# A change to a kernel

A Trainium2 kernel in Tile. Each change is traced through the code before it is run; then its result is given, and at the end why.

## The inputs

From the reference program:

~~~python
D_MODEL = 2048
BATCH = 1
SEQ = 256
DEPTH = 1
N_MEM = 256
MIX_W = D_MODEL // 2
GLA_HEADS = 4
GLA_DV = MIX_W // GLA_HEADS
GLA_DK = GLA_DV // 2
GLA_RANK = 16
GLA_TAU = 16.0
GLA_CHUNK = 64
SB_HEADS = 8
SB_DH = MIX_W // SB_HEADS
SB_BLOCK = 128
MEM_HEADS = 4
MEM_DH = MIX_W // MEM_HEADS
N_BRANCH = 3
D_FF = int(math.ceil(8 * D_MODEL / 3 / 256) * 256)
EPS = 1e-6
SPLIT_SIZES = [
    GLA_HEADS * GLA_DK,
    GLA_HEADS * GLA_DK,
    GLA_HEADS * GLA_DV,
    GLA_HEADS * GLA_DV,
    GLA_RANK,
    SB_HEADS * SB_DH,
    SB_HEADS * SB_DH,
    SB_HEADS * SB_DH,
    MEM_HEADS * MEM_DH,
    N_BRANCH * D_MODEL,
]
IN_W = int(sum(SPLIT_SIZES))
SPLIT_POINTS = [int(p) for p in np.cumsum(SPLIT_SIZES)[:-1]]
kernel_name = "hybrid_gla_stickbreaking_memxattn_gated"
_drawn_inputs = setup_inputs
def setup_inputs(seed: int = 0) -> dict:
    key = jax.random.key(seed)
    ks = jax.random.split(key, 24)
    L, D = DEPTH, D_MODEL
    def w(k, shape, fan_in):
        return jax.random.normal(k, shape, jnp.float32) * (fan_in ** -0.5)
    def gain(k, shape):
        return 1.0 + 0.02 * jax.random.normal(k, shape, jnp.float32)
    return {
        "x": jax.random.normal(ks[0], (BATCH, SEQ, D), jnp.float32),
        "mem": jax.random.normal(ks[1], (BATCH, N_MEM, D), jnp.float32),
        "attn_norm": gain(ks[2], (L, D)),
        "w_in": w(ks[3], (L, D, IN_W), D),
        "gla_w_a2": w(ks[4], (L, GLA_RANK, GLA_HEADS * GLA_DK), GLA_RANK),
        "gla_b_a": 0.1 * jax.random.normal(ks[5], (L, GLA_HEADS * GLA_DK), jnp.float32),
        "gla_out_norm": gain(ks[6], (L, GLA_DV)),
        "w_br_gla": w(ks[7], (L, GLA_HEADS * GLA_DV, D), GLA_HEADS * GLA_DV),
        "sb_q_norm": gain(ks[8], (L, SB_DH)),
        "sb_k_norm": gain(ks[9], (L, SB_DH)),
        "w_br_sb": w(ks[10], (L, SB_HEADS * SB_DH, D), SB_HEADS * SB_DH),
        "mem_norm": gain(ks[11], (L, D)),
        "w_mem_kv": w(ks[12], (L, D, 2 * MEM_HEADS * MEM_DH), D),
        "mem_q_norm": gain(ks[13], (L, MEM_DH)),
        "mem_k_norm": gain(ks[14], (L, MEM_DH)),
        "w_br_mem": w(ks[15], (L, MEM_HEADS * MEM_DH, D), MEM_HEADS * MEM_DH),
        "w_o": w(ks[16], (L, D, D), D),
        "ffn_norm": gain(ks[17], (L, D)),
        "w_gate_up": w(ks[18], (L, D, 2 * D_FF), D),
        "w_down": w(ks[19], (L, D_FF, D), D_FF),
    }
def setup_inputs(seed=0):
    import zlib
    import numpy as np
    out = dict(_drawn_inputs(seed))
    spreads = {}
    factors = {'attn_norm': 3.408,
     'gla_b_a': 4.056,
     'gla_out_norm': 8.0,
     'sb_q_norm': 29.378,
     'sb_k_norm': 25.3,
     'mem_norm': 8.0,
     'mem_q_norm': 8.0,
     'mem_k_norm': 8.0,
     'ffn_norm': 12.112}
    for name, (base, spread) in spreads.items():
        noise = np.random.default_rng([zlib.crc32(name.encode()), seed]).standard_normal(out[name].shape)
        drawn = base * np.exp(spread * noise) if base else spread * noise
        out[name] = __import__('jax').numpy.asarray(drawn.astype(out[name].dtype))
    for name, factor in factors.items():
        out[name] = (out[name] * factor).astype(out[name].dtype)
    return out
~~~

## The kernel

This version passes the check below. Parts that the changes do not touch are left out, as marked.

~~~python
from contextlib import ExitStack
import numpy as np
import concourse.bass as bass
import concourse.tile as tile
from concourse import mybir
from concourse._compat import with_exitstack
F32 = mybir.dt.float32
F32R = mybir.dt.float32r
I32 = mybir.dt.int32
AF = mybir.ActivationFunctionType
ALU = mybir.AluOpType
AX = mybir.AxisListType
P = 128
T = 256
D = 2048
KD = D // P
NB = 512
KG = 4
MIX = 1024
GH, GDK, GDV, GR, GC = 4, 128, 256, 16, 64
SH, SD = 8, 128
MH, MD = 4, 256
FF = 5632
EPS = 1e-6
TAU = 16.0
SP = KG
PAD = 96
A_GA = 3072
O_GQ, O_GK, O_GV, O_GR, O_SQ = 0, 512, 1024, 2048, 3072
O_SK, O_SV, O_MQ, O_G = O_SQ + MIX, O_SQ + 2 * MIX, O_SQ + 3 * MIX, O_SQ + 4 * MIX
VECS = {
# ... lines 32 to 40 left out
C_ID, C_STRICT, C_CAUSAL = 0, P, 2 * P
C_R = 3 * P
R_LATER, R_ONES, R_TRI, R_REST, R_IND = (P * i for i in range(5))
R_W = R_IND + 2
C_W = C_R + R_W
# ... lines 46 to 58 left out
    scale = [1, 1, 1, 1, 1, 1 / TAU, 1 / TAU, 1 / TAU]
    return np.concatenate([b.astype(np.float32) * np.float32(s) for b, s in zip(blocks, scale)], 1)
@with_exitstack
def trunk(ctx: ExitStack, tc: tile.TileContext, a, out):
    nc = tc.nc
    PS = bass.MemoryType.PSUM
    dve, act, pe = nc.vector, nc.scalar, nc.tensor
    const = ctx.enter_context(tc.tile_pool(name="const", bufs=1))
    IT = 2 * NB
    dram = ctx.enter_context(tc.tile_pool(name="dram", bufs=1, space=bass.MemoryType.DRAM))
    free_raw, splits, turn = [], [], [0]
    def widen(name, raw, w, side="right"):
        pool = tc.alloc_tile_pool(name=name, bufs=1, side=side, reuse_waits="tile")
        free_raw.extend([(pool, raw)] * raw)
        splits.extend([(pool, w)] * w)
        return pool
    def narrow(pool):
        for x in (free_raw, splits):
            x[:] = [y for y in x if y[0] is not pool]
        pool.release()
    pad = tc.alloc_tile_pool(name="pad", bufs=1, side="right")
    pad.tile([P, PAD], F32, name="pad")
    ring1 = widen("ring1", 3, 4)
    gog = tc.alloc_tile_pool(name="gog", bufs=2, side="right")
    small = ctx.enter_context(tc.tile_pool(name="small", bufs=2))
    main = ctx.enter_context(tc.tile_pool(name="main", bufs=1))
    xpool = ctx.enter_context(tc.tile_pool(name="xpool", bufs=1))
    fpool = ctx.enter_context(tc.tile_pool(name="fpool", bufs=1))
    ps = ctx.enter_context(tc.tile_pool(name="ps", bufs=4, space=PS))
    def acc():
        return ps.tile([P, NB], F32, tag="acc", name="acc", bufs=4)
    def tmp():
        return ps.tile([P, NB], F32, tag="tmp", name="tmp", bufs=4)
    background, making = [], set()
    def step():
        while background:
            try:
                return next(background[0])
            except StopIteration:
                background.pop(0)
    def flush():
        while background:
            step()
    def pipelined(stages, n, gap, pause=False):
        for r in range(n + gap * (len(stages) - 1)):
            for i in reversed(range(len(stages))):
                j = r - gap * i
                if 0 <= j < n:
                    stages[i](j)
                    yield
            if pause:
                yield
    def split(hi, lo, src, scale=None):
        if scale is None:
            act.copy(hi, src)
            dve.tensor_tensor(lo, src, hi.bitcast(F32), op=ALU.subtract)
        else:
            act.activation(hi, src, AF.Copy, scale=scale)
            dve.scalar_tensor_tensor(lo, src, scale, hi.bitcast(F32), op0=ALU.mult, op1=ALU.subtract)
    def rsqrt_mean(ss, n, width):
        m = small.tile([P, width], F32, name="rs_m", bufs=4)
        dve.tensor_scalar(m[:], ss, 1.0 / n, EPS, op0=ALU.mult, op1=ALU.add)
        h = small.tile([P, width], I32, name="rs_h", bufs=4)
        dve.tensor_scalar(h[:], m[:].bitcast(I32), 1, None, op0=ALU.logical_shift_right)
        yi = small.tile([P, width], I32, name="rs_i", bufs=4)
        dve.tensor_scalar(yi[:], h[:], float(0x5F3759DF), -1.0, op0=ALU.subtract, op1=ALU.mult)
        y = yi[:].bitcast(F32)
        for k in range(4):
            t = small.tile([P, width], F32, name="rs_t", bufs=4)
            dve.scalar_tensor_tensor(t[:], y, -0.5, y, op0=ALU.mult, op1=ALU.mult)
            dve.tensor_tensor(t[:], t[:], m[:], op=ALU.mult)
            yn = small.tile([P, width], F32, name=f"rs_y{k}", bufs=4)
            dve.scalar_tensor_tensor(yn[:], t[:], 1.5, y, op0=ALU.add, op1=ALU.mult)
            y = yn[:]
        return y
    def loads():
        slot = pool, bufs = free_raw.pop(0)
        return pool.tile([P, KG, NB], F32, tag="raw", name="raw", bufs=bufs), lambda: free_raw.append(slot)
    def parts():
        turn[0] += 1
        pool, n = splits[turn[0] % len(splits)]
        return [pool.tile([P, IT], F32R, tag=f"w{x}", name=f"w{x}", bufs=n) for x in "hl"]
    kit, halves = None, []
    def piece():
        if kit is not None:
            return kit.tile([P, NB], F32, tag="cv", name="cv", bufs=8)
        if not halves:
            two = gog.tile([P, 2, NB], F32, name="two", tag="g_og")
            halves.extend([two[:, 1], two[:, 0]])
        return halves.pop()
    def gemm(xs, w, c0, row0=0, first=(), load=nc.sync.dma_start):
        o = [acc() for _ in range(2)]
        nk = len(xs)
        sizes = list(first)
        sizes += [min(KG, nk - k) for k in range(sum(sizes), nk, KG)]
        k0 = 0
        for n in sizes:
            xp = [x() if callable(x) else x for x in xs[k0 : k0 + n]]
            raw, done = loads()
            r0 = row0 + k0
            load(raw[:, :n], w[c0 // NB, :, r0 : r0 + n])
            for g in range(0, n, 2):
                m = min(2, n - g)
                wh, wl = (x[:].rearrange("p (k n) -> p k n", k=2) for x in parts())
                split(wh[:, :m], wl[:, :m], raw[:, g : g + m])
                if g + m == n:
                    done()
                for t in range(2):
                    s = slice(t * P, (t + 1) * P)
                    for j in range(m):
                        xh, xl = xp[g + j]
                        k = k0 + g + j
                        pe.matmul(o[t][:], xh[:, s], wh[:, j], start=k == 0, stop=False)
                        pe.matmul(o[t][:], xh[:, s], wl[:, j], start=False, stop=False)
                        pe.matmul(o[t][:], xl[:, s], wh[:, j], start=False, stop=k == nk - 1)
                step()
            k0 += n
        return o
    def sgemm(xs, forms, w, blks, p, row0=0, late=False, moved=True):
        nk = len(xs)
        o = {(t, j): acc() for t in range(2) for j in range(2)}
        x0, x1 = tmp(), tmp()
        c, q, loaded, begun = {}, {}, {}, set()
        def load(j, k):
            raw, done = loads()
            n = min(KG, nk - k)
            nc.sync.dma_start(raw[:, :n], w[blks[j], :, row0 + k : row0 + k + n])
            return raw, done
        def mm(dst, xp, wh, wl, last):
            xh, xl = xp
            pe.matmul(dst[:], xh, wh, start=id(dst) not in begun, stop=False, skip_group_check=True)
            begun.add(id(dst))
            pe.matmul(dst[:], xh, wl, start=False, stop=False, skip_group_check=True)
            pe.matmul(dst[:], xl, wh, start=False, stop=last, skip_group_check=True)
        def half(raw, g):
            wh, wl = (x[:].rearrange("p (k n) -> p k n", k=2) for x in parts())
            split(wh, wl, raw[:, g : g + 2])
            return wh, wl
        def prod(dst, left, b, last, *sums):
            for g in range(0, p, 2):
                for to, of in sums:
                    x, y = (q[i][0][:, g : g + 2] for i in (to, of))
                    dve.tensor_tensor(x, x, y, op=ALU.add)
                wh, wl = half(q[b][0], g)
                for i in range(2):
                    mm(dst, left[g + i], wh[:, i], wl[:, i], last and g + i == p - 1)
                step()
        def single(h, t):
            return [[x[:, t * P : (t + 1) * P] for x in xs[h * SP + i]] for i in range(SP)]
        def formed(f):
            return [[x[:, f, i] for x in forms] for i in range(SP)]
        def made():
            while id(forms) in making:
                step()
        def put(at, *src):
            if late or at[0]:
                c[at] = piece()
                dst = c[at][:]
            else:
                dst = o[at][:]
                begun.add(id(o[at]))
            if len(src) == 1:
                act.copy(dst, src[0][:])
            else:
                dve.tensor_tensor(dst, src[0][:], src[1][:], op=ALU.subtract)
        def fetch(i, j, k):
            q[i] = load(j, k)
            loaded.update({(j, k + g): (q[i][0], g, None) for g in range(p, SP, 2)})
        def p1():
            fetch(21, 0, SP)
            prod(x0, single(1, 0), 21, False)
            put((0, 0), x0)
        def p2(last):
            fetch(11, 0, 0)
            prod(o[0, 0], single(0, 0), 11, last)
            if moved and not late:
                nc.gpsimd.dma_start(q[11][0][:, :p], q[21][0][:, :p], accum_op=ALU.add)
        def p3(last):
            if 12 not in q:
                fetch(12, 1, 0)
            prod(o[0, 1], formed(0), 12, last)
        def q4(last):
            prod(o[1, 0], single(0, 1), 11, last, *([] if moved and not late else [(11, 21)]))
        def p5():
            fetch(22, 1, SP)
            prod(x1, formed(1), 21, True, (21, 22))
            c["p5"] = piece()
            act.copy(c["p5"][:], x1[:])
        def p6():
            if 12 not in q:
                fetch(12, 1, 0)
            nc.gpsimd.dma_start(q[22][0][:, :p], q[12][0][:, :p], accum_op=ALU.add)
            prod(x0, formed(2), 21, False, (21, 12))
            put((0, 1), c["p5"], x0)
        def p7():
            prod(x0, formed(3), 22, True)
            put((1, 0), x0)
            put((1, 1), c["p5"], x0)
# ... lines 257 to 282 left out
        for n, (what, *args) in enumerate(seq):
# ... lines 284 to 289 left out
            for j in range(2):
                if j not in gone and (p7,) not in seq[n + 1 :] and not {(0, j), (1, j)} & left:
                    gone.append(j)
                    def result(t, j=j):
                        if (t, j) in c:
                            dve.tensor_tensor(c[t, j][:], o[t, j][:], c[t, j][:], op=ALU.add)
                            return c[t, j][:]
                        return o[t, j][:]
                    yield j, result
    def form_tiles():
        return [fpool.tile([P, 4, SP, P], F32R, name=f"s{x}", tag=f"s{x}") for x in "hl"]
    def make_forms(parts, place):
        def add(dst, a, b, op=ALU.add):
            dve.tensor_tensor(dst, a, b, op=op)
        def make():
            a = {}
            for k in range(2):
                for i in range(2):
                    at = piece()
                    a[i, k] = at[:].rearrange("p (k t) -> p k t", k=SP)
                    n = 0
                    for h, l in parts:
                        m = h.shape[1]
                        lo, hi = max(k * SP, n), min((k + 1) * SP, n + m)
                        if lo < hi:
                            add(
                                a[i, k][:, lo - k * SP : hi - k * SP],
                                *(x[:, lo - n : hi - n, i * P : (i + 1) * P].bitcast(F32) for x in (h, l)),
                            )
                        n += m
                    yield
            a11, a12, a21, a22 = a[0, 0], a[0, 1], a[1, 0], a[1, 1]
            for f, dst, x, y, op in (
                (1, a21, a22, a21, ALU.subtract),
                (3, a22, a12, a22, ALU.subtract),
                (2, a12, a21, a12, ALU.subtract),
                (0, a11, a11, a12, ALU.add),
            ):
                add(dst, x, y, op)
                yield
                split(place[0][:, f], place[1][:, f], dst)
                yield
            making.remove(id(place))
        making.add(id(place))
        background.append(make())
        return place
    def transpose(dst, src):
        pe.transpose(dst, src, ident)
    def load_T(tiles, src, gain, stage):
# ... lines 339 to 341 left out
        def chunk(k):
            if k not in have:
                g, G = (k, 1) if k < 2 else (k // 2 * 2, 2)
                have.update(range(g, g + G))
                r = stage.tile([P, 2, T], F32, name="xraw", tag="xraw", bufs=6)
# ... lines 347 to 355 left out
    def token_rstd(name, src, r, n):
        ss = const.tile([P, 2], F32, name=f"{name}_ss")
        for t in range(2):
            raw, done = loads()
            x = raw[:].rearrange("p g n -> p (g n)")
            nc.sync.dma_start(x, src[t * P : (t + 1) * P, :])
            act.activation(x, x, AF.Square, accum_out=ss[:, t : t + 1])
            done()
            yield
        y = rsqrt_mean(ss[:], D, 2)
        dve.tensor_copy(r[:], y)
        dve.tensor_scalar(n[:], y, -1.0, None, op0=ALU.mult)
    def evac(dst, o, rstd):
        for t in range(2):
            act.activation(dst[:, t], o[t][:], AF.Copy, scale=rstd[:, t : t + 1])
    def project(dst, xs, w, c0, rstd):
        for n in range(0, MIX, NB):
            evac(dst[:, :, n : n + NB], gemm(xs, w, c0 + n), rstd)
    def normed_T(dst, src, heads, dim, gain, scratch):
        ss = small.tile([P, 2, heads], F32, name="hn_ss")
# ... lines 376 to 405 left out
    w_in, w_kv = a["w_in"], a["w_mem_kv"]
    vecs = const.tile([P, sum(VECS.values())], F32, name="vecs")
    def first():
        nc.scalar.dma_start(vecs[:], a["vecs"])
        act.preload_act_table_set("natural_log_exp_and_others")
# ... lines 411 to 417 left out
    opool = tc.alloc_tile_pool(name="mems", bufs=2, side="right", reuse_waits="tile")
    sec = tc.alloc_tile_pool(name="sec", bufs=1)
    def section(name, tag):
        return sec.tile([P, 2, MIX], F32, tag=tag, name=name)
    def pair(name):
        t = main.tile([P, 2, 2, MIX], F32, tag="resid", name=name)
        return t[:, 0], t[:, 1]
    def chunks(t):
        return t.rearrange("p a b -> p (a b)").rearrange("p (c t) -> p c t", c=8)
# ... lines 427 to 429 left out
    mempool = tc.alloc_tile_pool(name="mempool", bufs=2)
    zeros = mempool.tile([P, NB], mybir.dt.bfloat16, name="zeros", bufs=1)
    dve.memset(zeros[:], 0.0)
    idle = tmp()
    for _ in range(8):
        pe.matmul(idle[:], zeros[:, :P], zeros[:], start=True, stop=True)
    def outT():
        return [opool.tile([P, 8, T], F32R, tag="o", name=f"o{x}", bufs=4) for x in "hl"]
    mems = load_T([outT(), outT()], a["memT"], g_mem, mempool)
    cst = const.tile([P, C_R], F32, name="cst")
    cr = const.tile([P, R_W], F32R, name="cr")
    r_mem, nr_mem, r_x, nr_x = (const.tile([P, 2], F32, name=n) for n in ("r_mem", "nr_mem", "r_x", "nr_x"))
    def load_consts():
        raw, done = loads()
        r = raw[:].rearrange("p g n -> p (g n)")
        nc.sync.dma_start(r[:, :C_W], a["consts"])
        act.copy(cst[:], r[:, :C_R])
        act.copy(cr[:], r[:, C_R:C_W])
        done()
        yield
# ... lines 450 to 453 left out
    xtiles = [xpool.tile([P, KD, T], F32R, name=f"xT{x}", tag=f"xT{x}") for x in "hl"]
    xs = load_T([xtiles], a["xT"], g_attn, mempool)
    ind = cr[:, R_IND : R_IND + 2]
    later, ones, tri, rest = (cr[:, i : i + P] for i in (R_LATER, R_ONES, R_TRI, R_REST))
    g_sqs = const.tile([P, 1], F32, name="g_sqs")
    dve.tensor_scalar(g_sqs[:], gain["sb_q_norm"], SD**-0.5, None, op0=ALU.mult)
    background += [token_rstd("mem", a["mem"], r_mem, nr_mem), load_consts()]
    o1 = gemm(mems, w_kv, NB)
    flush()
    evac(mk[:, :, :NB], o, r_mem)
    evac(mk[:, :, NB:], o1, r_mem)
    def load_x():
        for k in range(0, KD, 2):
            xs[k]()
            yield
    background.append(normed_T(mkT, mk, MH, MD, g_mk, lambda: mempool.tile([P, NB], F32, name="hn_sq", tag="hn")))
    background.append(load_x())
    background.append(token_rstd("x", a["x"], r_x, nr_x))
    project(mv, mems, w_kv, MIX, r_mem)
    flush()
    xs = [x() for x in xs]
    mempool.release()
    att = tc.alloc_tile_pool(name="att", bufs=2)
    pre = widen("pre", 1, 0, "left")
    opool.release()
    def ring(tag, bufs, dtype=F32):
        return att.tile([P, NB], dtype, tag=tag, name=tag, bufs=bufs)
    def ra():
        return ring("ra", 4)
    def rb():
        return ring("rb", 2)
    def rc():
        return ring("rc", 2, F32R)
    def rd():
        return ring("rd", 2, F32R)
    def outside(name):
        return dram.tile([P, 8, T], F32, name=name)
    def put_out(o, c, src):
        for i in range(src.shape[1] // T):
            v = att.tile([P, T], F32, name="out", tag="out", bufs=2)
            act.copy(v[:], src[:, i * T : (i + 1) * T])
            nc.scalar.dma_start(o[:, c + i], v[:])
    def fetch_out(o):
        high, low = outT()
        def work():
            raw, done = loads()
            v = raw[:].rearrange("p g n -> p (g n)").rearrange("p (c t) -> p c t", c=8)
            nc.sync.dma_start(v, o[:])
            yield
            for c in range(0, 8, 4):
                split(high[:, c : c + 4], low[:, c : c + 4], v[:, c : c + 4])
                if c == 4:
                    done()
                yield
        background.append(work())
        return high, low
    od_mem, od_sb = outside("od_mem"), outside("od_sb")
    m_pr, m_prT = {}, {}
    def m_scores(h):
# ... lines 513 to 518 left out
        mx = small.tile([P, 2], F32, name="mx")
        dve.tensor_reduce(mx[:], sv, axis=AX.X, op=ALU.max)
        dve.tensor_scalar(mx[:], mx[:], -(MD**-0.5), None, op0=ALU.mult)
        m_pr[h] = pr = ra()[:].rearrange("p (a b) -> p a b", a=2)
        sm = small.tile([P, 2], F32, name="sm")
        for t in range(2):
            act.activation(
                pr[:, t], sv[:, t], AF.Exp, bias=mx[:, t : t + 1], scale=MD**-0.5, accum_out=sm[:, t : t + 1]
            )
        dve.reciprocal(sm[:], sm[:])
        for t in range(2):
            dve.tensor_scalar(pr[:, t], pr[:, t], sm[:, t : t + 1], None, op0=ALU.mult)
    def m_turn(h):
        pr = m_pr.pop(h)
        pt = tmp()
        for m in range(2):
            for t in range(2):
                transpose(pt[:, m * T + t * P : m * T + (t + 1) * P], pr[:, t, m * P : (m + 1) * P])
        m_prT[h] = prT = rb()[:].rearrange("p (a b) -> p a b", a=2)
        act.copy(prT.rearrange("p m t -> p (m t)"), pt[:])
    def m_out(h):
# ... lines 540 to 550 left out
        put_out(od_mem, 2 * h, o[:])
    def wide(dst, c0, p=SP):
        for j, result in sgemm(xs, sx, w_in, (c0 // NB, c0 // NB + 1), p):
            for t in range(2):
                v = dst[:, t, j * NB : (j + 1) * NB]
                act.activation(v, result(t), AF.Copy, scale=r_x[:, t : t + 1])
    sx = make_forms([xtiles], form_tiles())
# ... lines 558 to 567 left out
    skT_sv = main.tile([P, 2, 2, MIX], F32, tag="resid", name="skT_sv")
# ... lines 569 to 575 left out
    wide(sv_, O_SV)
    def sigmoid(dst, o, t, table):
        if table:
            act.activation(dst, o, AF.Sigmoid, scale=r_x[:, t : t + 1])
        else:
            act.activation(dst, o, AF.Exp, scale=nr_x[:, t : t + 1])
            dve.tensor_scalar(dst, dst, 3e38, None, op0=ALU.min)
            act.activation(dst, dst, AF.Ln, bias=1.0)
            act.activation(dst, dst, AF.Exp, scale=-1.0)
    W = 3 * P
    def diagonal(x):
        return x[:, :W].rearrange("p (b q) -> p b q", b=3)[:, 0:3:2, :]
    strict2 = strict.unsqueeze(1).to_broadcast([P, 2, P])
    s_l, s_n = {}, {}
    def s_scores(h):
# ... lines 591 to 597 left out
        nl = rb()
        dve.scalar_tensor_tensor(nl[:, :W], z[:, :W], 0.0, ls[:, :W], op0=ALU.max, op1=ALU.add)
        dve.scalar_tensor_tensor(ls[:, :W], z[:, :W], 0.0, ls[:, :W], op0=ALU.min, op1=ALU.subtract)
        dve.tensor_tensor(diagonal(nl), diagonal(nl), strict2, op=ALU.mult)
        s_n[h] = nh, nlo = rc(), rd()
        split(nh[:, :W], nlo[:, :W], nl[:, :W])
    def s_rest(h):
        ls = s_l[h]
        r = tmp()
        for i, n in enumerate(s_n.pop(h)):
            pe.matmul(r[:, :W], later, n[:, :W], start=i == 0, stop=False)
            pe.matmul(r[:, P:T], ones, n[:, T:W], start=False, stop=i == 1)
        dve.tensor_tensor(ls[:, :W], ls[:, :W], r[:, :W], op=ALU.subtract)
        act.activation(ls[:, :W], ls[:, :W], AF.Exp)
        dve.tensor_tensor(diagonal(ls), diagonal(ls), strict2, op=ALU.mult)
    def s_out(h):
        ls = s_l.pop(h)
        o = tmp()
        pe.matmul(o[:, 0:T], sv_[:, 0, h * SD : (h + 1) * SD], ls[:, 0:T], start=True, stop=False)
        pe.matmul(o[:, P:T], sv_[:, 1, h * SD : (h + 1) * SD], ls[:, T:W], start=False, stop=True)
        put_out(od_sb, h, o[:, :T])
    flush()
    background.append(pipelined((s_scores, s_rest, s_out), SH, 1, True))
    gqk, gv = section("gqk", "a"), section("gv", "d")
    wide(gqk, O_GQ, 2)
    wide(gv, O_GV, 2)
    flush()
    sqT = None
    gr = section("gr", "b")
    for j, result in sgemm(xs, sx, w_in, (O_GR // NB, O_GR // NB + 1), SP):
        for t in range(2):
            sg, o = ra()[:], result(t)
            sigmoid(sg, o, t, False)
            v = gr[:, t, j * NB : (j + 1) * NB]
            act.activation(v, o, AF.Copy, scale=r_x[:, t : t + 1])
            dve.tensor_tensor(v, v, sg, op=ALU.mult)
    narrow(ring_a)
    opool = tc.alloc_tile_pool(name="opool", bufs=4, side="right", reuse_waits="tile")
    narrow(pre)
    gl = tc.alloc_tile_pool(name="gl", bufs=1, reuse_waits="tile")
    def gate():
        return piece()[:] if kit is not None else gl.tile([P, NB], F32, tag="sg", name="sg", bufs=2)[:]
    S = [gl.tile([P, GDV], F32, name=f"S{h}", bufs=1) for h in range(GH)]
    o_gla, g_og = [], []
    causal4 = causal.bitcast(I32).unsqueeze(1).to_broadcast([P, GH, P])
    def gla():
        for t in range(2):
            ls, e = ra(), rb()
# ... lines 646 to 648 left out
            u = tmp()
            pe.matmul(u[:], gaT[:, t * P : (t + 1) * P], e[:GR], start=True, stop=True)
            dve.scalar_tensor_tensor(ls[:], u[:], r_x[:, t : t + 1], ls[:], op0=ALU.mult, op1=ALU.add)
            e = rb()
            act.activation(e[:], ls[:], AF.Abs)
            act.activation(e[:], e[:], AF.Exp, scale=-1.0)
            act.activation(e[:], e[:], AF.Ln, bias=1.0)
            dve.scalar_tensor_tensor(ls[:], ls[:], 0.0, e[:], op0=ALU.min, op1=ALU.subtract)
            lh, ll = rc(), rd()
            split(lh[:], ll[:], ls[:])
            yield
            yield
            yield
            b, bl, dc = tmp(), tmp(), tmp()
            for dst, w in ((b, tri), (bl, rest)):
                pe.matmul(dst[:], w, lh[:], start=True, stop=False)
                pe.matmul(dst[:], w, ll[:], start=False, stop=True)
            for h in range(GH):
                for i, l in enumerate((lh, ll)):
# ... lines 668 to 671 left out
            act.activation(qe[:], b[:], AF.Exp)
            act.activation(ke[:], b[:], AF.Exp, scale=-1.0)
            act.activation(kd[:], bl[:], AF.Exp)
            dec = small.tile([P, 2 * GH], F32, name="g_dec")
            act.activation(dec[:], dc[:, : 2 * GH], AF.Exp)
            dve.scalar_tensor_tensor(qe[:], gqk[:, t, :512], GDK**-0.5, qe[:], op0=ALU.mult, op1=ALU.mult)
            dve.tensor_tensor(ke[:], gqk[:, t, 512:], ke[:], op=ALU.mult)
            dve.tensor_tensor(kd[:], gqk[:, t, 512:], kd[:], op=ALU.mult)
            yield
            yield
            turned = []
            for src in (qe, ke):
                p = tmp()
                for h in range(GH):
                    transpose(p[:, h * P : (h + 1) * P], src[:, h * GDK : (h + 1) * GDK])
                turned.append(rb()[:].rearrange("p (h t) -> p h t", h=GH))
                dve.tensor_copy(turned[-1].rearrange("p h t -> p (h t)"), p[:])
                yield
            qeT, keT = turned
            yield
            p = tmp()
            for h in range(GH):
                pe.matmul(p[:, h * P : (h + 1) * P], keT[:, h], qeT[:, h], start=True, stop=True)
            sT = ra()[:].rearrange("p (h t) -> p h t", h=GH)
            nc.gpsimd.memset(sT, 0.0)
            dve.copy_predicated(sT, causal4, p[:].rearrange("p (h t) -> p h t", h=GH))
            yield
            yield
            og = gog.tile([P, GH, GDV], F32, name="g_og", tag="g_og")
            ss = small.tile([P, GH], F32, name="g_ss")
            o = [tmp(), tmp()]
            ov = [o[h // 2][:, h % 2 * GDV : (h % 2 + 1) * GDV] for h in range(GH)]
            vh = [gv[:, t, h * GDV : (h + 1) * GDV] for h in range(GH)]
            for c in range(2):
                s = slice(c * GC, (c + 1) * GC)
                for h in range(GH):
                    if c == 0:
                        pe.matmul(ov[h], sT[:, h], vh[h], start=h % 2 == 0, stop=False, skip_group_check=True)
                    if (t, c) != (0, 0):
                        pe.matmul(ov[h][s], qeT[:, h, s], S[h][:], start=False, stop=c == 1, skip_group_check=True)
                if (t, c) != (1, 1):
                    d = [tmp(), tmp()]
                    for h in range(GH):
                        dh = d[h // 2][:, h % 2 * GDV : (h % 2 + 1) * GDV]
                        pe.matmul(dh, kd[s, h * GDK : (h + 1) * GDK], vh[h][s], start=True, stop=True)
                        if (t, c) == (0, 0):
                            dve.tensor_copy(S[h][:], dh)
                        else:
                            f = dec[:, 2 * h + c : 2 * h + c + 1]
                            dve.scalar_tensor_tensor(S[h][:], S[h][:], f, dh, op0=ALU.mult, op1=ALU.add)
                    yield
                    yield
            for h in range(GH):
                act.activation(og[:, h], ov[h], AF.Square, accum_out=ss[:, h : h + 1])
                dve.tensor_copy(og[:, h], ov[h])
            y = rsqrt_mean(ss[:], GDV, GH)
            yield
            dve.tensor_tensor(og[:], og[:], y.unsqueeze(2).to_broadcast([P, GH, GDV]), op=ALU.mult)
            yield
            ogf = og[:].rearrange("p h d -> p (h d)")
            dve.tensor_tensor(ogf, ogf, gr[:, t], op=ALU.mult)
            yield
            g_og.append(ogf)
    def gla_T():
        o_gla.extend(outT())
        for t, ogf in enumerate(g_og):
            for c in range(0, 8, 4):
                for e_ in range(2):
                    p = tmp()
                    for q in range(2):
                        ch = c + e_ + 2 * q
                        transpose(p[:, q * P : (q + 1) * P], ogf[:, ch * P : (ch + 1) * P])
                    split(
                        *(x[:, c + e_ : c + e_ + 3 : 2, t * P : (t + 1) * P] for x in o_gla),
                        p[:, :T].rearrange("p (c t) -> p c t", c=2),
                        g_gla[:, e_ : e_ + 1],
                    )
                    yield
    steps = gla()
    next(steps)
    raw, done = loads()
    raw = raw[:].rearrange("p g n -> p (g n)").rearrange("p (k n) -> p k n", k=KD)
    nc.sync.dma_start(raw, a["w_ga"])
    p = tmp()
    for k0 in range(0, KD, 8):
        hi, lo = (x[:].rearrange("p (k n) -> p k n", k=8) for x in parts())
        split(hi, lo, raw[:, k0 : k0 + 8])
        if k0 == 8:
            done()
        for j in range(8):
            xh, xl = xs[k0 + j]
            pe.matmul(p[:, :T], hi[:, j], xh, start=k0 + j == 0, stop=False)
            pe.matmul(p[:, :T], hi[:, j], xl, start=False, stop=False)
            pe.matmul(p[:, :T], lo[:, j], xh, start=False, stop=k0 + j == KD - 1)
    gaT = gl.tile([GR, T], F32, name="gaT", bufs=1)
    dve.tensor_copy(gaT[:], p[:GR, :T])
    o_mem = fetch_out(od_mem)
    background.append(steps)
    def to_chunks(src, n, hi, lo, gain):
        yield
        for c in range(0, 4, 2):
            p = tmp()
            for q in range(2):
                for t in range(2):
                    i = n + (c + q) * P
                    transpose(p[:, q * T + t * P : q * T + (t + 1) * P], src[t][:, i : i + P])
            if gain is None:
                split(*(x[:, c : c + 2].rearrange("p c t -> p (c t)") for x in (hi, lo)), p[:])
            else:
                for q in range(2):
                    i = n // P + c + q
                    split(hi[:, c + q], lo[:, c + q], p[:, q * T : (q + 1) * T], gain[:, i : i + 1])
            yield
    merged = main.tile([P, 2, D], F32, name="merged", tag="resid")
    def merge(g, y, n, first):
        for t in range(2):
            m = merged[:, t, n : n + NB]
            if first:
                dve.tensor_tensor(m, y[t][:], g[t], op=ALU.mult)
            else:
                dve.tensor_tensor(g[t], y[t][:], g[t], op=ALU.mult)
                dve.tensor_tensor(m, m, g[t], op=ALU.add)
    def pairs(t):
        return [(t[0][:, k], t[1][:, k]) for k in range(8)]
    xo = pairs(o_mem)
    for n in range(0, D, NB):
        g = gemm(xs, w_in, O_G + n)
        if n + NB == D:
            flush()
            gl.release()
            att.release()
            sec.release()
            ring2 = widen("ring2", 3, 1, "left")
            kit = mrg = tc.alloc_tile_pool(name="mrg", bufs=1, reuse_waits="tile")
            o_sb = fetch_out(od_sb)
        sg = [gate() for _ in range(2)]
        for t in range(2):
            sigmoid(sg[t], g[t][:], t, False)
        merge(sg, gemm(xo, a["w_br_mem"], n), n, True)
    background.append(gla_T())
    tm, later_on = [], []
    for b, w_br in ((1, "w_br_sb"), (0, "w_br_gla")):
        if b == 0:
            flush()
        xo = pairs((o_gla, o_sb)[b])
        for n0 in range(0, D, 2 * NB):
            gs = []
            k = (b * D + n0) // NB
            for _, result in sgemm(xs, sx, a["w_gate"], (k, k + 1), 4):
                gs.append([piece()[:] for t in range(2)])
                for t in range(2):
                    act.activation(gs[-1][t], result(t), AF.Sigmoid, scale=r_x[:, t : t + 1])
            if b == 0 and n0 > 0:
                sm_ = make_forms(tm[:1], form_tiles())
            for n, g in zip((n0, n0 + NB), gs):
                merge(g, gemm(xo, a[w_br], n), n, False)
                if b == 0:
                    if n == n0:
                        tm.append(outT())
                    part = [x[:, n // NB % 2 * 4 : n // NB % 2 * 4 + 4] for x in tm[-1]]
                    (background if len(tm) == 1 else later_on).append(
                        to_chunks([merged[:, t] for t in range(2)], n, *part, None)
                    )
    background[:0] = later_on
    ms = pairs(tm[0]) + pairs(tm[1])
    hh = xpool.tile([P, KD, T], F32R, name="hh", tag="xTh")
    hl = xpool.tile([P, KD, T], F32R, name="hl", tag="xTl")
    x2 = None
    x2d = dram.tile([P, 2, D], F32, name="x2d")
    ss = small.tile([P, 2, 4], F32, name="x2_ss", bufs=1)
    for n0 in range(0, D, 2 * NB):
        xr = []
        for n in (n0, n0 + NB):
            xr.append(gog.tile([P, 2, NB], F32, name="xr", tag="g_og"))
            nc.sync.dma_start(xr[-1][:], a["x"][:, n : n + NB].rearrange("(t p) n -> p t n", p=P))
        for j, result in sgemm(ms, sm_, a["w_o"], (n0 // NB, n0 // NB + 1), 2, late=n0 == 0):
            if x2 is None:
                x2 = main.tile([P, 2, D], F32, name="x2", tag="resid")
            n = n0 + j * NB
            for t in range(2):
                v = x2[:, t, n : n + NB]
                dve.tensor_tensor(v, result(t), xr[j][:, t], op=ALU.add)
                act.activation(xr[j][:, t], v, AF.Square, accum_out=ss[:, t, n // NB : n // NB + 1])
                nc.gpsimd.dma_start(x2d[:, t, n : n + NB], v)
            k = n // P
            background.append(
                to_chunks([x2[:, t] for t in range(2)], n, hh[:, k : k + 4], hl[:, k : k + 4], g_ffn)
            )
    hs = [(hh[:, k], hl[:, k]) for k in range(KD)]
    s2 = small.tile([P, 2], F32, name="s2")
    dve.tensor_reduce(s2[:], ss[:], axis=AX.X, op=ALU.add)
    r2 = const.tile([P, 2], F32, name="r2")
    dve.tensor_copy(r2[:], rsqrt_mean(s2[:], D, 2))
    mrg.release()
    opool.release()
    gog.release()
    ring3 = widen("ring3", 0, 1)
    kit = ffn = tc.alloc_tile_pool(name="ffn", bufs=1, reuse_waits="tile")
    sf = make_forms([(hh, hl)], form_tiles())
    NF = FF // NB
    for part in (range(0, 4), range(4, 8), range(8, NF)):
        fs, tiles = [], []
        for i in part:
# ... lines 875 to 883 left out
            f = [kit.tile([P, 4, T], F32R, name=f"f{x}", bufs=4) for x in "hl"]
# ... lines 885 to 887 left out
            if len(tiles) == 2:
                sd = main.tile([P, 2, 4, SP, P], F32R, name="sd", tag="resid")
                sd = make_forms(tiles, [sd[:, 0], sd[:, 1]])
        final = part[-1] == NF - 1
        if final:
            x2s = [fpool.tile([P, D], F32, tag=f"s{x}", name="x2s") for x in "hl"]
            for t in range(2):
                nc.gpsimd.dma_start(x2s[t][:], x2d[:, t])
        def stored(n, result, width=NB):
            for t in range(2):
                for c in range(0, NB, width):
                    v = x2s[t][:, n + c : n + c + width]
                    dve.tensor_tensor(v, v, result(t)[:, c : c + width], op=ALU.add)
                    nc.sync.dma_start(out[t * P : (t + 1) * P, n + c : n + c + width], v)
        for n0 in range(0, D, 2 * NB):
            if final and n0 > 0:
                for n in (n0, n0 + NB):
                    o = gemm(fs, a["w_down"], n, row0=4 * part[0])
                    stored(n, lambda t: o[t], NB // 2 if n + NB == D else NB)
                continue
            blks = (n0 // NB, n0 // NB + 1)
            for j, result in sgemm(fs, sd, a["w_down"], blks, 4, row0=4 * part[0], moved=False):
                n = n0 + j * NB
                if final:
                    stored(n, result)
                    continue
                for t in range(2):
                    v = piece()
                    act.copy(v[:], result(t))
                    nc.gpsimd.dma_start(x2d[:, t, n : n + NB], v[:], accum_op=ALU.add)
    for pool in (ffn, ring3, ring2, ring1, pad):
        pool.release()
def kernel(**inputs):
    import concourse.bacc as bacc
    from concourse.bass_utils import run_bass_kernel_spmd
    def cols(v):
        return np.ascontiguousarray(v.reshape(-1, P).T)
    v = {k: np.asarray(x)[0] for k, x in inputs.items()}
    arrays = {
        "x": v["x"],
        "xT": np.ascontiguousarray(v["x"].T),
        "mem": v["mem"],
        "memT": np.ascontiguousarray(v["mem"].T),
        "gla_b_a": np.ascontiguousarray(np.broadcast_to(v["gla_b_a"], (P, v["gla_b_a"].size))),
        "consts": constants(),
    }
    def tiled(w):
        k, n = w.shape
        return np.ascontiguousarray(w.reshape(k // P, P, n // NB, NB).transpose(2, 1, 0, 3))
    w = v["w_in"]
    arrays["w_ga"] = np.ascontiguousarray(w[:, A_GA : A_GA + P].reshape(KD, P, P).transpose(1, 0, 2))
    w = np.concatenate([w[:, :A_GA], w[:, A_GA + GR :]], 1)
    arrays["w_in"] = tiled(np.concatenate([w[:, :O_G], w[:, O_G + 2 * D :]], 1))
    arrays["w_gate"] = tiled(w[:, O_G : O_G + 2 * D])
    arrays["gla_w_a2"] = v["gla_w_a2"]
    arrays["vecs"] = np.concatenate([cols(v[n]) for n in VECS], 1)
    for n in ("w_mem_kv", "w_br_gla", "w_br_sb", "w_br_mem"):
        arrays[n] = tiled(v[n])
    arrays["w_o"] = tiled(v["w_o"])
    arrays["w_gate_up"] = tiled(v["w_gate_up"])
    arrays["w_down"] = tiled(v["w_down"])
    nc = bacc.Bacc("TRN2", target_bir_lowering=False, num_devices=1, dynamic_dma_scratch_size=2048)
    a = {
        n: nc.dram_tensor(f"in_{n}", x.shape, mybir.dt.from_np(x.dtype), kind="ExternalInput").ap()
        for n, x in arrays.items()
    }
    out = nc.dram_tensor("out", (T, D), F32, kind="ExternalOutput").ap()
    with tile.TileContext(nc) as tc:
        trunk(tc, a, out)
    r = run_bass_kernel_spmd(nc, [{f"in_{n}": x for n, x in arrays.items()}], core_ids=[0])
    return r.results[0]["out"][None]
~~~

## The check

Each version is built for the chip and then run in the instruction-level simulator with its race detector on. The run must end, and the outputs must be finite and agree with the reference within bounds. A version can fail by a data race, a semaphore race, a deadlock, NaN or inf, wrong values, a read of memory that it has not written, or a refusal by the build. The simulator fills memory that was never written with NaN and refuses most reads of bytes that still belong to an earlier tile. Tile gives a tile its slot at its first write; tiles of one tag take their slots in the order in which the code first writes them, while other ready work may be reordered; a deadlock over slots is found when the kernel is built.

## Change 1, to the kernel above

~~~diff
--- before.py
+++ after.py
@@ -146,7 +146,7 @@
             two = gog.tile([P, 2, NB], F32, name="two", tag="g_og")
             halves.extend([two[:, 1], two[:, 0]])
         return halves.pop()
-    def gemm(xs, w, c0, row0=0, first=(), load=nc.sync.dma_start):
+    def gemm(xs, w, c0, row0=0, first=(), load=nc.sync.dma_start, fine=False):
         o = [acc() for _ in range(2)]
         nk = len(xs)
         sizes = list(first)
@@ -171,6 +171,8 @@
                         pe.matmul(o[t][:], xh[:, s], wh[:, j], start=k == 0, stop=False)
                         pe.matmul(o[t][:], xh[:, s], wl[:, j], start=False, stop=False)
                         pe.matmul(o[t][:], xl[:, s], wh[:, j], start=False, stop=k == nk - 1)
+                    if fine and t == 0:
+                        step()
                 step()
             k0 += n
         return o
@@ -635,8 +637,9 @@
     opool = tc.alloc_tile_pool(name="opool", bufs=4, side="right", reuse_waits="tile")
     narrow(pre)
     gl = tc.alloc_tile_pool(name="gl", bufs=1, reuse_waits="tile")
-    def gate():
-        return piece()[:] if kit is not None else gl.tile([P, NB], F32, tag="sg", name="sg", bufs=2)[:]
+    def pause(n):
+        for _ in range(n):
+            yield
     S = [gl.tile([P, GDV], F32, name=f"S{h}", bufs=1) for h in range(GH)]
     o_gla, g_og = [], []
     causal4 = causal.bitcast(I32).unsqueeze(1).to_broadcast([P, GH, P])
@@ -656,9 +659,7 @@
             dve.scalar_tensor_tensor(ls[:], ls[:], 0.0, e[:], op0=ALU.min, op1=ALU.subtract)
             lh, ll = rc(), rd()
             split(lh[:], ll[:], ls[:])
-            yield
-            yield
-            yield
+            yield from pause(4)
             b, bl, dc = tmp(), tmp(), tmp()
             for dst, w in ((b, tri), (bl, rest)):
                 pe.matmul(dst[:], w, lh[:], start=True, stop=False)
@@ -677,8 +678,7 @@
             dve.scalar_tensor_tensor(qe[:], gqk[:, t, :512], GDK**-0.5, qe[:], op0=ALU.mult, op1=ALU.mult)
             dve.tensor_tensor(ke[:], gqk[:, t, 512:], ke[:], op=ALU.mult)
             dve.tensor_tensor(kd[:], gqk[:, t, 512:], kd[:], op=ALU.mult)
-            yield
-            yield
+            yield from pause(3)
             turned = []
             for src in (qe, ke):
                 p = tmp()
@@ -686,17 +686,16 @@
                     transpose(p[:, h * P : (h + 1) * P], src[:, h * GDK : (h + 1) * GDK])
                 turned.append(rb()[:].rearrange("p (h t) -> p h t", h=GH))
                 dve.tensor_copy(turned[-1].rearrange("p h t -> p (h t)"), p[:])
-                yield
+                yield from pause(2)
             qeT, keT = turned
-            yield
+            yield from pause(2)
             p = tmp()
             for h in range(GH):
                 pe.matmul(p[:, h * P : (h + 1) * P], keT[:, h], qeT[:, h], start=True, stop=True)
             sT = ra()[:].rearrange("p (h t) -> p h t", h=GH)
             nc.gpsimd.memset(sT, 0.0)
             dve.copy_predicated(sT, causal4, p[:].rearrange("p (h t) -> p h t", h=GH))
-            yield
-            yield
+            yield from pause(3)
             og = gog.tile([P, GH, GDV], F32, name="g_og", tag="g_og")
             ss = small.tile([P, GH], F32, name="g_ss")
             o = [tmp(), tmp()]
@@ -719,8 +718,7 @@
                         else:
                             f = dec[:, 2 * h + c : 2 * h + c + 1]
                             dve.scalar_tensor_tensor(S[h][:], S[h][:], f, dh, op0=ALU.mult, op1=ALU.add)
-                    yield
-                    yield
+                    yield from pause(3)
             for h in range(GH):
                 act.activation(og[:, h], ov[h], AF.Square, accum_out=ss[:, h : h + 1])
                 dve.tensor_copy(og[:, h], ov[h])
@@ -765,7 +763,7 @@
             pe.matmul(p[:, :T], lo[:, j], xh, start=False, stop=k0 + j == KD - 1)
     gaT = gl.tile([GR, T], F32, name="gaT", bufs=1)
     dve.tensor_copy(gaT[:], p[:GR, :T])
-    o_mem = fetch_out(od_mem)
+    o_mem, o_sb = fetch_out(od_mem), None
     background.append(steps)
     def to_chunks(src, n, hi, lo, gain):
         yield
@@ -782,20 +780,20 @@
                     i = n // P + c + q
                     split(hi[:, c + q], lo[:, c + q], p[:, q * T : (q + 1) * T], gain[:, i : i + 1])
             yield
-    merged = main.tile([P, 2, D], F32, name="merged", tag="resid")
-    def merge(g, y, n, first):
-        for t in range(2):
-            m = merged[:, t, n : n + NB]
-            if first:
-                dve.tensor_tensor(m, y[t][:], g[t], op=ALU.mult)
-            else:
-                dve.tensor_tensor(g[t], y[t][:], g[t], op=ALU.mult)
-                dve.tensor_tensor(m, m, g[t], op=ALU.add)
     def pairs(t):
         return [(t[0][:, k], t[1][:, k]) for k in range(8)]
-    xo = pairs(o_mem)
+    merged = main.tile([P, 2, D], F32, name="merged", tag="resid")
+    ysd = dram.tile([P, 2, D], F32, name="ysd")
     for n in range(0, D, NB):
-        g = gemm(xs, w_in, O_G + n)
+        o = gemm(pairs(o_mem), a["w_br_mem"], n, fine=True)
+        for t in range(2):
+            act.copy(merged[:, t, n : n + NB], o[t][:])
+        if n == NB:
+            rest_of = background[:]
+            background.clear()
+            o_sb = fetch_out(od_sb)
+            background.extend(rest_of)
+    for n in range(0, D, NB):
         if n + NB == D:
             flush()
             gl.release()
@@ -803,35 +801,52 @@
             sec.release()
             ring2 = widen("ring2", 3, 1, "left")
             kit = mrg = tc.alloc_tile_pool(name="mrg", bufs=1, reuse_waits="tile")
-            o_sb = fetch_out(od_sb)
-        sg = [gate() for _ in range(2)]
-        for t in range(2):
-            sigmoid(sg[t], g[t][:], t, False)
-        merge(sg, gemm(xo, a["w_br_mem"], n), n, True)
+        o = gemm(pairs(o_sb), a["w_br_sb"], n, fine=True)
+        for t in range(2):
+            y = gl.tile([P, NB], F32, name="y", tag="y", bufs=2) if kit is None else piece()
+            act.copy(y[:], o[t][:])
+            nc.gpsimd.dma_start(ysd[:, t, n : n + NB], y[:])
     background.append(gla_T())
     tm, later_on = [], []
-    for b, w_br in ((1, "w_br_sb"), (0, "w_br_gla")):
+    for b in (2, 1, 0):
         if b == 0:
             flush()
-        xo = pairs((o_gla, o_sb)[b])
+            xo = pairs(o_gla)
         for n0 in range(0, D, 2 * NB):
+            yr = []
+            if b == 1:
+                for n in (n0, n0 + NB):
+                    yr.append(gog.tile([P, 2, NB], F32, name="yr", tag="g_og"))
+                    nc.sync.dma_start(yr[-1][:], ysd[:, :, n : n + NB])
             gs = []
             k = (b * D + n0) // NB
-            for _, result in sgemm(xs, sx, a["w_gate"], (k, k + 1), 4):
+            for j, result in sgemm(xs, sx, a["w_gate"], (k, k + 1), 4):
                 gs.append([piece()[:] for t in range(2)])
                 for t in range(2):
-                    act.activation(gs[-1][t], result(t), AF.Sigmoid, scale=r_x[:, t : t + 1])
-            if b == 0 and n0 > 0:
+                    g = gs[-1][t]
+                    act.activation(g, result(t), AF.Sigmoid, scale=r_x[:, t : t + 1])
+                    m = merged[:, t, n0 + j * NB : n0 + (j + 1) * NB]
+                    if b == 2:
+                        dve.tensor_tensor(m, m, g, op=ALU.mult)
+                    elif b == 1:
+                        dve.tensor_tensor(g, yr[j][:, t], g, op=ALU.mult)
+                        dve.tensor_tensor(m, m, g, op=ALU.add)
+            if b:
+                continue
+            if n0 > 0:
                 sm_ = make_forms(tm[:1], form_tiles())
             for n, g in zip((n0, n0 + NB), gs):
-                merge(g, gemm(xo, a[w_br], n), n, False)
-                if b == 0:
-                    if n == n0:
-                        tm.append(outT())
-                    part = [x[:, n // NB % 2 * 4 : n // NB % 2 * 4 + 4] for x in tm[-1]]
-                    (background if len(tm) == 1 else later_on).append(
-                        to_chunks([merged[:, t] for t in range(2)], n, *part, None)
-                    )
+                y = gemm(xo, a["w_br_gla"], n)
+                for t in range(2):
+                    m = merged[:, t, n : n + NB]
+                    dve.tensor_tensor(g[t], y[t][:], g[t], op=ALU.mult)
+                    dve.tensor_tensor(m, m, g[t], op=ALU.add)
+                if n == n0:
+                    tm.append(outT())
+                part = [x[:, n // NB % 2 * 4 : n // NB % 2 * 4 + 4] for x in tm[-1]]
+                (background if len(tm) == 1 else later_on).append(
+                    to_chunks([merged[:, t] for t in range(2)], n, *part, None)
+                )
     background[:0] = later_on
     ms = pairs(tm[0]) + pairs(tm[1])
     hh = xpool.tile([P, KD, T], F32R, name="hh", tag="xTh")
@@ -937,8 +952,8 @@
     w = v["w_in"]
     arrays["w_ga"] = np.ascontiguousarray(w[:, A_GA : A_GA + P].reshape(KD, P, P).transpose(1, 0, 2))
     w = np.concatenate([w[:, :A_GA], w[:, A_GA + GR :]], 1)
-    arrays["w_in"] = tiled(np.concatenate([w[:, :O_G], w[:, O_G + 2 * D :]], 1))
-    arrays["w_gate"] = tiled(w[:, O_G : O_G + 2 * D])
+    arrays["w_in"] = tiled(w[:, :O_G])
+    arrays["w_gate"] = tiled(w[:, O_G:])
     arrays["gla_w_a2"] = v["gla_w_a2"]
     arrays["vecs"] = np.concatenate([cols(v[n]) for n in VECS], 1)
     for n in ("w_mem_kv", "w_br_gla", "w_br_sb", "w_br_mem"):
~~~

### Trace

1. Hunks in order.
- `gemm` gains `fine=False`, and with it a `step()` after the `t == 0` matmuls. This touches only the trace order of background work.
- `gate()` (tag `sg` in `gl`) goes; `pause(n)` arrives.
- The `yield`s in `gla` become longer pauses.
- `o_mem, o_sb = fetch_out(od_mem), None`.
- `merge` goes. `merged` (tag `resid`) is now filled by `act.copy` from a first loop of `gemm(pairs(o_mem), ..., fine=True)`; `o_sb` is fetched at `n == NB`; a DRAM tile `ysd` is new.
- A second loop multiplies `o_sb` by `w_br_sb` and stores through `y` (tag `y` in `gl`, later `cv`) into `ysd`.
- The gate loop runs `b` over 2, 1, 0, with `yr` tiles (tag `g_og`) for `b == 1`.
- On the host, `w_in` stops at `O_G` and `w_gate` takes all columns from `O_G`.

2. Host layout. After the rank columns are removed, the order is 3072 columns of gq, gk, gv, gr, then sq, sk, sv, mq of 1024 each, so `O_G` = 7168. The remaining 3 * 2048 = 6144 columns make 12 blocks of 512. Index `k = (b * D + n0) // NB` is 8 and 10 for `b == 2`, 4 and 6 for `b == 1`, 0 and 2 for `b == 0`; the greatest block is 11. Branch order is gla, sb, mem, which agrees with `(o_gla, o_sb)[b]` before the change. The one printed use of `w_in` past `O_G` was `gemm(xs, w_in, O_G + n)`, and it is removed.

3. First trip of the first new loop. Who writes `o_mem` before `gemm(pairs(o_mem), a["w_br_mem"], 0, fine=True)` reads it? `fetch_out` makes two tiles with `high, low = outT()`, defines `work()`, and ends with `background.append(work())`. A generator does nothing until it is advanced. Its first advance issues `nc.sync.dma_start(v, o[:])`, the second splits chunks 0 to 3 into `high` and `low`, and the third splits chunks 4 to 7.

4. Which advances lie between that append and the first matmul? After `o_mem, o_sb = fetch_out(od_mem), None` come `background.append(steps)`, definitions, `merged = main.tile(...)` and `ysd = dram.tile(...)`. None calls `step()` or `flush()`. The parts of `gla` left out do not matter here, since `steps` is only queued, behind `work()` at best.

5. Inside `gemm`, `nk` = 8 and `sizes` = [4, 4]. For `n` = 4: `xp = [x() if callable(x) else x ...]` finds tuples of APs, so nothing is run. `loads()`, the weight DMA, `parts()` and `split` touch only `raw` and the `w` tiles. Then `g` = 0, `t` = 0, `j` = 0: `pe.matmul(o[t][:], xh[:, s], wh[:, j], start=k == 0, ...)` with `xh` = `o_mem[0][:, 0]`. At most zero advances have happened.

6. Follow the steps on. Assuming `work()` heads the queue:
- t = 0 reads chunks 0 and 1, tokens 0 to 127; then the new `fine` step runs advance 1 (the load into a `raw` slot).
- t = 1 reads chunks 0 and 1, tokens 128 to 255; then the closing `step()` runs advance 2, the first write of `high[:, 0:4]`.
- At `g` = 2, t = 0 reads chunks 2 and 3, now written; the step runs advance 3 for chunks 4 to 7.

So twelve matmuls (two chunks, two token halves, three products) are traced before any write of their stationary operand. If older work headed the queue, the write would come later still.

7. Can dependency tracking reverse this? Tile tracks RAW, WAR and WAW from the access history in the order of the code. The splits come after these matmuls, so they are writers after readers; they must follow the reads. No reordering can put the data there first. A tile gets its slot at its first write, and these tiles have none yet at the read. The bytes are either never written or those of an earlier tile. The finding is an unwritten read on the first trip, whatever the schedule.

8. Did the earlier code have the writes first? There the loop opened with `gemm(xs, w_in, O_G + n)`, with `nk` = 16, four groups of two pairs, hence eight `step()` calls before `gemm(xo, ...)`. `work()` needs three. The change removed exactly these eight advances.

9. `o_sb`. At `n == NB` the queue is copied, cleared, and `work()` placed in front. Two more `fine` gemms (n = 1024 and 1536) follow, each with 2 * 2 * 2 = 8 advances, so its splits are traced before `gemm(pairs(o_sb), ...)`. This read is served.

10. Slots of tag `o` (4). `o_mem` and `o_sb` take four. `o_gla` waits on the last read of `o_mem`, which is in the first loop; `tm[0]` waits on `o_sb`, last read in the second loop; `tm[1]` waits on `o_gla`, and its writes are held in `later_on` until after the gla gemms. No cycle shows.

11. `g_og` slots (2). Both `og` tiles live until `gla_T`, which yields 8 times. The `b == 2` sgemms step before `yr` is made at `b == 1`, though part of `sgemm` is left out. Each printed `prod` with p = 4 steps twice, and `p1` and `p2` alone give four per call. Two calls, with the many further products, pass 8.

12. `y` and `ysd`. `y` is 2 slots of 2 KiB, as `sg` was, while `kit is None`; at `n` = 1536 `gl` is released after `flush()` and `piece()` serves instead. `ysd` lies in the `dram` pool, so its four column blocks are tracked as a tile, and `yr` reads follow their writes in the code. `act.copy` from PSUM to SBUF and DMA from SBUF are legal, as the Trainium skill's PSUM page gives ScalarE reads and DMA needs SBUF.

13. Weighing. The gate layout, `o_sb` order and `ysd` traffic close. The read of chunks 0 and 1 of `o_mem` before the splits is certain and comes first among the new work. NaN downstream would only follow from that read, and a builder complaint about the missing writer would be the same fault. The forecast is failure by a read of memory that was not written.

Verdict before the run: it reads memory that it has not written, or goes out of bounds (chance of passing: 3 in 100).

### Result

The version read memory that it had not written, or went out of bounds.

~~~text
RuntimeError: Attempt to read data for sbuf tensor oh_3748 (id: 660) accessed memory that's potentially conflicting with
  - wh_3589 (line 140, id: 636)
~~~

## Trying a fix

Steps 3 to 7 found this: `oh_3748` is the `high` tile of `o_mem`, and `wh_3589` a `parts()` tile, the earlier owner of its bytes. The repair is to trace all three advances of `work()` before the first `w_br_mem` matmul; step 9 finds `o_sb` already served.

~~~diff
--- before.py
+++ after.py
@@ -765,4 +765,5 @@
     dve.tensor_copy(gaT[:], p[:GR, :T])
     o_mem, o_sb = fetch_out(od_mem), None
+    flush()
     background.append(steps)
     def to_chunks(src, n, hi, lo, gain):
~~~

The `flush()` stands before `steps` is queued, so it drains the fetch alone and leaves the `gla` pauses interleaved with the gemms. Both splits then precede every read of `o_mem`. The fetch takes one `raw` slot and returns it before the next gemm. What remains is a fault hidden behind this one, in the `g_og` turns of `yr`, the `ysd` traffic or left-out lines; slot counts there appear to close. Chance of passing: 85 in 100.

The patched version passed the check.

The run confirms that draining `work()` before the first `w_br_mem` gemm removes the unwritten read, and no second fault showed; the patched version was not run on a chip. This cures the fault by moving the writes ahead of the reads. It gives up interleaving the fetch of `o_mem` with gemm steps. Three `step()` calls just before the first new loop would serve too, since `work()` precedes `steps` in the queue.

## Why change 1 failed

The rule comes from the code and the check: a generator in `background` issues nothing until `step()` or `flush()` advances it, and the simulator refuses most reads of bytes that still belong to an earlier tile. In the passing kernel the same `fetch_out(od_mem)` was protected by `gemm(xs, w_in, O_G + n)`, whose steps ran ahead of the first read. On a chip the unrepaired order would take whatever bytes the slot held as stationary operand for columns 0 to 511 of `merged`: likely wrong values, not run.

The trace in hindsight. Steps 3 to 6 decided it: no advance between the append and the first matmul, then advance 2 only after both token halves. Step 8 counted what the change had removed, eight advances against three needed.

The result settles step 7's alternative: the bytes were an earlier tile's. Step 6 assumed that `work()` heads the queue, which does not alter the outcome. Step 11 rested partly on the left-out part of `sgemm`. The patched version keeps the gate, `ysd` and `o_sb` order that steps 2, 9 and 12 closed, and passes with them.

To carry over. When a change moves or removes a loop whose `step()` calls ran queued generators, count the advances between each `background.append` and the first read of the tiles that generator fills.
